# A change to a kernel

A Trainium2 kernel in Tile. Each change is traced through the code before it is run; then its result is given, and at the end why.

## The inputs

From the reference program:

~~~python
D_MODEL = 1024
BATCH = 1
SEQ = 256
DEPTH = 2
CHUNK = 128
N_SGU_GROUPS = 8
SGU_WIDTH = D_MODEL
SGU_GROUP = SGU_WIDTH // N_SGU_GROUPS
DIFF_HEAD_DIM = 64
N_DIFF_HEADS = D_MODEL // (2 * DIFF_HEAD_DIM)
DIFF_QK_WIDTH = N_DIFF_HEADS * 2 * DIFF_HEAD_DIM
DIFF_V_WIDTH = N_DIFF_HEADS * 2 * DIFF_HEAD_DIM
Q_BLOCK = 128
ROPE_THETA = 10000.0
N_BRANCH = 2
IN_WIDTH = 2 * SGU_WIDTH + 2 * DIFF_QK_WIDTH + DIFF_V_WIDTH + N_BRANCH * D_MODEL
SPLITS = [SGU_WIDTH, 2 * SGU_WIDTH, 2 * SGU_WIDTH + DIFF_QK_WIDTH,
          2 * SGU_WIDTH + 2 * DIFF_QK_WIDTH,
          2 * SGU_WIDTH + 2 * DIFF_QK_WIDTH + DIFF_V_WIDTH]
D_FF = 2816
ALPHA = (2.0 * DEPTH) ** 0.25
BETA = (8.0 * DEPTH) ** -0.25
LN_EPS = 1e-5
kernel_name = "hybrid_sgu_diffattn_macaron_deepnorm"
_drawn_inputs = setup_inputs
def setup_inputs(seed: int = 0) -> dict:
    key = jax.random.key(seed)
    ks = jax.random.split(key, 20)
    f32 = jnp.float32
    nrm = lambda k, shape, s: jax.random.normal(k, shape, f32) * s
    x = jax.random.normal(ks[0], (BATCH, SEQ, D_MODEL), f32)
    w_in = nrm(ks[1], (DEPTH, D_MODEL, IN_WIDTH), D_MODEL ** -0.5)
    gate_b = nrm(ks[2], (DEPTH, N_BRANCH, D_MODEL), 0.02)
    sgu_ln_g = 1.0 + nrm(ks[3], (DEPTH, SGU_WIDTH), 0.02)
    sgu_ln_b = nrm(ks[4], (DEPTH, SGU_WIDTH), 0.02)
    sgu_w = nrm(ks[5], (DEPTH, N_SGU_GROUPS, CHUNK, CHUNK), CHUNK ** -0.5)
    sgu_b = 1.0 + nrm(ks[6], (DEPTH, N_SGU_GROUPS, CHUNK), 0.02)
    lam = nrm(ks[7], (DEPTH, 4, DIFF_HEAD_DIM), 0.1)
    diff_ln_g = 1.0 + nrm(ks[8], (DEPTH, 2 * DIFF_HEAD_DIM), 0.02)
    w_branch = jnp.concatenate([
        nrm(ks[9], (DEPTH, 1, SGU_WIDTH, D_MODEL), BETA * SGU_WIDTH ** -0.5),
        nrm(ks[10], (DEPTH, 1, DIFF_V_WIDTH, D_MODEL), BETA * DIFF_V_WIDTH ** -0.5)], axis=1)
    w_out = nrm(ks[11], (DEPTH, D_MODEL, D_MODEL), BETA * D_MODEL ** -0.5)
    ffn_w1 = nrm(ks[12], (DEPTH, 2, D_MODEL, D_FF), D_MODEL ** -0.5)
    ffn_w3 = nrm(ks[13], (DEPTH, 2, D_MODEL, D_FF), D_MODEL ** -0.5)
    ffn_w2 = nrm(ks[14], (DEPTH, 2, D_FF, D_MODEL), BETA * D_FF ** -0.5)
    ln_g = 1.0 + nrm(ks[15], (DEPTH, 3, D_MODEL), 0.02)
    ln_b = nrm(ks[16], (DEPTH, 3, D_MODEL), 0.02)
    return {"x": x, "w_in": w_in, "gate_b": gate_b, "sgu_ln_g": sgu_ln_g,
            "sgu_ln_b": sgu_ln_b, "sgu_w": sgu_w, "sgu_b": sgu_b, "lam": lam,
            "diff_ln_g": diff_ln_g, "w_branch": w_branch, "w_out": w_out,
            "ffn_w1": ffn_w1, "ffn_w3": ffn_w3, "ffn_w2": ffn_w2,
            "ln_g": ln_g, "ln_b": ln_b}
def setup_inputs(seed=0):
    import zlib
    import numpy as np
    out = dict(_drawn_inputs(seed))
    spreads = {}
    factors = {'gate_b': 8.0,
     'sgu_ln_g': 161.768,
     'sgu_ln_b': 161.522,
     'sgu_b': 96.049,
     'lam': 3.78,
     'diff_ln_g': 33.259}
    for name, (base, spread) in spreads.items():
        noise = np.random.default_rng([zlib.crc32(name.encode()), seed]).standard_normal(out[name].shape)
        drawn = base * np.exp(spread * noise) if base else spread * noise
        out[name] = __import__('jax').numpy.asarray(drawn.astype(out[name].dtype))
    for name, factor in factors.items():
        out[name] = (out[name] * factor).astype(out[name].dtype)
    return out
~~~

## The kernel

This version passes the check below.

~~~python
import math
from contextlib import ExitStack, contextmanager, nullcontext
import numpy as np
import concourse.bass as bass
import concourse.tile as tile
from concourse import mybir
from concourse._compat import with_exitstack
from concourse.masks import make_causal_mask, make_identity
F32 = mybir.dt.float32
F32R = mybir.dt.float32r
BF16 = mybir.dt.bfloat16
I32 = mybir.dt.int32
U16 = mybir.dt.uint16
AF = mybir.ActivationFunctionType
ALU = mybir.AluOpType
AX = mybir.AxisListType
P = 128
D = 1024
T = 256
NT = T // P
KT = D // P
DEPTH = 2
DFF = 2816
FT = DFF // P
NB = 5
FB = 4 * NB
FA = FB - 4
HEADS = 8
HD = 64
GROUPS = 8
ALPHA = (2.0 * DEPTH) ** 0.25
EPS = 1e-5
CH = 2048
HC = CH // 2
NEG = -1e30
ROPE_THETA = 10000.0
STEP = 1000
WARM = 37
BIG = 3e38
RAW, HL = 4, 8
RSQRT_START = -554050368.0
def lambda_init(layer):
    return 0.8 - 0.6 * math.exp(-0.3 * layer)
@with_exitstack
def trunk(ctx, tc, x, xT, w13a, w13b, w2, wb, wqk, wa, wbr, wo, gateb, sgug, sgub, sguwT, sgubias, lam, diffg,
          lng, lnb, lngT, lnbT, cosT, sinT, out):
    nc = tc.nc
    V, A, G, PE = nc.vector, nc.scalar, nc.gpsimd, nc.tensor
    ctx.enter_context(tc.manual_schedule(engines={mybir.EngineType.PE}))
    const = ctx.enter_context(tc.tile_pool(name="const", bufs=1))
    raw_pool = ctx.enter_context(tc.tile_pool(name="raw", bufs=RAW))
    hi_pool = ctx.enter_context(tc.tile_pool(name="hi", bufs=HL))
    lo_pool = ctx.enter_context(tc.tile_pool(name="lo", bufs=HL))
    xs = ctx.enter_context(tc.tile_pool(name="xs", bufs=2))
    act = ctx.enter_context(tc.tile_pool(name="act", bufs=26))
    res = ctx.enter_context(tc.tile_pool(name="res", bufs=2))
    tmp = ctx.enter_context(tc.tile_pool(name="tmp", bufs=2))
    small = ctx.enter_context(tc.tile_pool(name="small", bufs=3))
    psum = ctx.enter_context(tc.tile_pool(name="psum", bufs=4, space=bass.MemoryType.PSUM))
    serial = [0]
    def name(s):
        serial[0] += 1
        return f"{s}_{serial[0]}"
    def bank():
        return psum.tile([P, 512], F32, tag="main", name=name("bank"))
    def side_bank():
        return psum.tile([P, 512], F32, tag="side", name=name("sbank"))
    def slots(s, n, dtype=F32):
        return [act.tile([P, 512], dtype, tag="slot", name=name(s)) for _ in range((n + 1) // 2)]
    def view(tiles, per=2):
        return lambda k: tiles[k // per][:, (k % per) * T : (k % per + 1) * T]
    def both(k):
        return x_cat[k // 4][:, k % 4]
    def parts(f):
        return (lambda k: f(k)[:, :T]), (lambda k: f(k)[:, T:])
    def t512(s, n=3):
        return tmp.tile([P, 512], F32, tag="main", name=name(s), bufs=n)
    def s512(s, n=4):
        return tmp.tile([P, 512], F32, tag="side", name=name(s), bufs=n)
    def sm(s, n, dtype=F32, bufs=2):
        return small.tile([P, n], dtype, tag=f"{s}{n}", name=name(s), bufs=bufs)
    chunk = [0]
    def step():
        chunk[0] += 1
        tc.cur_priority = chunk[0] * STEP
    tc.cur_priority = 0
    @contextmanager
    def soon():
        was = tc.cur_priority
        tc.cur_priority = max(0, was - 2 * STEP)
        yield
        tc.cur_priority = was
    clock = [0.0]
    tasks = []
    def beat(w):
        clock[0] += w
        for task in list(tasks):
            if task[0] <= clock[0]:
                turn(task)
    def turn(task):
        try:
            task[0] = clock[0] + next(task[1])
        except StopIteration:
            tasks.remove(task)
    def beside(task, delay):
        tasks.append([clock[0] + delay, task])
    def finish_tasks():
        while tasks:
            for task in list(tasks):
                turn(task)
    latest, added, emptied, silu, turned_by, loaded, spread = [None, None], [None], [None], [None], [None], [None], [None]
    def behind(ins):
        return tc.issue_after(ins) if ins is not None else nullcontext()
    def stream(src, width=CH, sub=HC, lent=(), after=(None, None)):
        step()
        raw = raw_pool.tile([P, CH], F32, tag="raw", name=name("raw"))
        loaded[0] = nc.sync.dma_start(raw[:, :width], src).ins
        out = []
        for o in range(0, width, HC):
            if o // HC in lent:
                hi, lo = ([act.tile([P, 512], F32R, tag="slot", name=name(n)) for _ in range(2)] for n in ("lhi", "llo"))
                at = [(hi[j], lo[j]) for j in range(2)]
            else:
                hi = hi_pool.tile([P, HC], F32R, tag="hi", name=name("whi"))
                lo = lo_pool.tile([P, HC], F32R, tag="lo", name=name("wlo"))
                at = [(hi[:, p : p + sub], lo[:, p : p + sub]) for p in range(0, HC, sub)]
            for p, (h, w) in zip(range(0, HC, sub), at):
                r = raw[:, o + p : o + p + sub]
                with behind(latest[0]):
                    A.activation(h, r, AF.Copy)
                with behind(after[o // HC] or latest[1]):
                    V.tensor_tensor(out=w, in0=r, in1=h.bitcast(F32), op=ALU.subtract)
            out.append((hi, lo))
        return out
    def planes(v):
        return v.bitcast(U16).rearrange("p (w c) -> p w c", w=2)
    def numbers(v):
        return v.bitcast(U16).rearrange("p (c w) -> p w c", w=2)
    def parted(src, out):
        for w in range(2):
            G.tensor_copy(out=planes(out)[:, w], in_=numbers(src)[:, w])
    def moved(src, out):
        for w in range(2):
            nc.sync.dma_start(planes(out)[:, w].rearrange("p (k t) -> p k t", t=P), planes(src)[:, w], transpose=True)
    def joined(src, out, eng):
        for w in range(2):
            eng.tensor_copy(out=numbers(out)[:, w], in_=planes(src)[:, w])
    def transposed(src, out, via, first, second, eng):
        parted(src, out)
        yield first
        with behind(loaded[0]):
            moved(out, via)
        yield second
        joined(via, out, eng)
    def split(hi, lo, src):
        a = A.activation(hi, src, AF.Copy)
        return a.ins, V.tensor_tensor(out=lo, in0=src, in1=hi.bitcast(F32), op=ALU.subtract).ins
    def rsqrt(v, eps):
        ve, y = sm("ve", 1), sm("yi", 1, I32)
        V.tensor_scalar(out=ve, in0=v, scalar1=eps, scalar2=None, op0=ALU.add)
        V.tensor_scalar(out=y, in0=ve.bitcast(I32), scalar1=-0.5, scalar2=RSQRT_START, op0=ALU.mult, op1=ALU.add)
        y = y.bitcast(F32)
        for e in (-26 / 27, -8 / 9, -2 / 3):
            a, z = sm("nwa", 1), sm("nwy", 1)
            V.tensor_scalar(out=a, in0=y, scalar1=y, scalar2=ve, op0=ALU.mult, op1=ALU.mult)
            V.tensor_scalar(out=z, in0=a, scalar1=3.0 * 2.0 ** e, scalar2=y, op0=ALU.subtract, op1=ALU.mult)
            y = z
        return y
    def rsqrt4(u, v, scale):
        ve, y = sm("ve", 4), sm("yi", 4, I32)
        with behind(added[0]):
            V.tensor_tensor(out=ve, in0=u, in1=v, op=ALU.add)
        V.tensor_scalar(out=ve, in0=ve, scalar1=scale, scalar2=None, op0=ALU.mult)
        V.tensor_scalar(out=y, in0=ve.bitcast(I32), scalar1=-0.5, scalar2=RSQRT_START, op0=ALU.mult, op1=ALU.add)
        y = y.bitcast(F32)
        for e in (-26 / 27, -8 / 9, -2 / 3):
            a, z = sm("nwa", 4), sm("nwy", 4)
            V.tensor_tensor(out=a, in0=y, in1=y, op=ALU.mult)
            V.tensor_tensor(out=a, in0=a, in1=ve, op=ALU.mult)
            V.scalar_tensor_tensor(out=z, in0=a, scalar=3.0 * 2.0 ** e, in1=y, op0=ALU.subtract, op1=ALU.mult)
            y = z
        return y
    def three(ps, xh, xl, w_hi, w_lo, start, stop):
        for n, (w, xx) in enumerate([(w_hi, xh), (w_lo, xh), (w_hi, xl)]):
            PE.matmul(ps, xx, w, start=start and n == 0, stop=stop and n == 2)
    def gemm_a2(srcs, xc, zs, rs=lambda: s512("r"), scale=1.0):
        b, got = [], []
        for src in srcs:
            got += stream(src)
            for hi, _ in got[-2:]:
                b.append(bank())
                for k in range(KT):
                    PE.matmul(b[-1], hi[:, k * P : (k + 1) * P], xc(k), start=k == 0, stop=False)
                beat(0.65)
        for n, (_, lo) in enumerate(got):
            s = slice(n % 2 * T, (n % 2 + 1) * T)
            if n % 2 == 0:
                r, z = rs(), zs(n // 2)
            for k in range(KT):
                PE.matmul(b[n][:, :T], lo[:, k * P : (k + 1) * P], xc(k)[:, :T], start=False, stop=k == KT - 1)
            emptied[0] = A.activation(r[:, s], b[n][:, T:], AF.Copy, scale=scale).ins
            if scale == 1.0:
                a = V.tensor_tensor(out=z[:, s], in0=b[n][:, :T], in1=r[:, s], op=ALU.add)
            else:
                a = V.scalar_tensor_tensor(out=z[:, s], in0=b[n][:, :T], scalar=scale, in1=r[:, s], op0=ALU.mult,
                                           op1=ALU.add)
            added[0] = a.ins
            beat(0.35)
            if n % 2:
                yield n // 2, z
    def rows_b(ps, t, k0, piece, xh, xl, kts, c0=0, n=512):
        hi, lo = piece
        for j in range(2):
            k, o = k0 + j, j * 512 + c0
            wh, wl = (w[j][:, c0 : c0 + n] if isinstance(w, list) else w[:, o : o + n] for w in (hi, lo))
            three(ps[:, :n], xh(k)[:, t * P : (t + 1) * P], xl(k)[:, t * P : (t + 1) * P], wh, wl,
                  k == 0, k == kts - 1)
        beat(n / 1024)
    def gemm_b(src, kts, xh, xl, done, tail=4, last=()):
        blocks = [[(bank(), c, n) for c, n in (last if t else ()) or ((0, 512),)] for t in range(NT)]
        held = []
        for c in range(0, kts, 4):
            nk = min(4, kts - c)
            for i, piece in enumerate(stream(src[:, c * 512 : (c + nk) * 512], nk * 512)):
                k = c + 2 * i
                if k >= kts - tail:
                    held.append((k, piece))
                    continue
                for t in range(NT):
                    for ps, o, n in blocks[t]:
                        rows_b(ps, t, k, piece, xh, xl, kts, o, n)
        for t in range(NT):
            for ps, o, n in blocks[t]:
                for k, piece in held:
                    rows_b(ps, t, k, piece, xh, xl, kts, o, n)
                done(t, ps[:, :n], o, n)
    def gemm_b2(srcs, xh, xl, done, norm=None):
        lent, after = [()] * 4, [(None, None)] * 4
        if norm:
            lent = [(0, 1), (0,), (), ()]
            after[1:3] = (None, norm.ends[0]), (norm.ends[0], norm.ends[0])
        ps = [[bank() for _ in range(2)] for _ in range(NT)]
        got = [[None] * 4 for _ in range(2)]
        for t in range(NT):
            for c in range(2):
                if norm:
                    norm.ready(t, c)
                    after[3] = [norm.xlo.get((0, 1))] * 2
                for m in range(2):
                    n = 2 * c + m
                    if t == 0:
                        got[m][2 * c : 2 * c + 2] = stream(srcs[m][:, c * CH : (c + 1) * CH], sub=512, lent=lent[n],
                                                           after=after[n])
                    for i in range(2 * c, 2 * c + 2):
                        rows_b(ps[t][m], t, 2 * i, got[m][i], xh, xl, KT)
            with behind(latest[0] if t == 0 else None):
                done(t, ps[t])
    def gemm_first(srcs, done):
        step()
        ps = [[bank() for _ in range(2)] for _ in range(NT)]
        raw = [[raw_pool.tile([P, CH], F32, tag="raw", name=name("raw")) for _ in range(2)] for _ in range(2)]
        for k0, nk in ((0, 1), (1, 1), (2, 1), (3, 1), (4, 2), (6, 2)):
            xr = slots("xraw", 2)[0][:, : nk * T]
            nc.sync.dma_start(xr, xT[:, k0 * T : (k0 + nk) * T])
            c, k = k0 // 4, k0 % 4
            if nk == 2 or k % 2 == 0:
                w = [[p.tile([P, HC], F32R, tag=n, name=name("w" + n)) for p, n in ((hi_pool, "hi"), (lo_pool, "lo"))]
                     for _ in range(2)]
            for m in range(2):
                (A if k0 + m == 0 else nc.sync).dma_start(raw[c][m][:, k * 512 : (k + nk) * 512],
                                                          srcs[m][:, k0 * 512 : (k0 + nk) * 512])
            x = x_cat[c][:, k : k + nk]
            split(x[:, :, :T], x[:, :, T:], xr.rearrange("p (k t) -> p k t", k=nk))
            ws = [[[v[:, (k + j) % 2 * 512 : (k + j) % 2 * 512 + 512] for v in w[m]] for m in range(2)]
                  for j in range(nk)]
            for j in range(nk):
                for m in range(2):
                    split(*ws[j][m], raw[c][m][:, (k + j) * 512 : (k + j + 1) * 512])
            end = k0 + nk == KT
            for ts in ((0,), (1,)) if end else ((0, 1),):
                for j in range(nk):
                    for m in range(2):
                        hi, lo = ws[j][m]
                        for y, o in ((hi, 0), (hi, T), (lo, 0)):
                            for t in ts:
                                PE.matmul(ps[t][m], x[:, j, o + t * P : o + (t + 1) * P], y,
                                          start=k0 + j == 0 and o == 0 and y is hi,
                                          stop=k0 + j == KT - 1 and y is lo)
                        beat(0.25 * len(ts))
                if end:
                    done(ts[0], ps[ts[0]])
    warm = const.tile([P, P], BF16, name="warm")
    V.memset(warm, 0.0)
    A.activation(sm("first", 1), warm[:, :1], AF.Silu)
    b = side_bank()
    for _ in range(WARM):
        PE.matmul(b[:, :P], warm, warm, start=True, stop=True)
    x_cat = [xs.tile([P, 4, 512], F32R, tag="x", name=name("x")) for _ in range(2)]
    ident = const.tile([P, P], F32, name="ident")
    make_identity(nc, ident)
    mask = const.tile([P, T], F32, name="mask")
    cos_t = const.tile([P, T], F32, name="cos_t")
    sin_t = const.tile([P, T], F32, name="sin_t")
    dgs = const.tile([P, DEPTH], F32, name="dgs")
    gbh = const.tile([P, DEPTH, 2, KT], F32, name="gbh")
    ln_g, ln_b = (const.tile([P, DEPTH, 3, KT], F32, name=n) for n in ("ln_g", "ln_b"))
    neg_lam = []
    x_tok = [res.tile([P, D], F32, tag="y", name=name("xtok")) for _ in range(NT)]
    def setup(after):
        G.memset(mask[:, :P], 0.0)
        make_causal_mask(nc, mask[:, P:], NEG)
        lam_t = s512("lam").rearrange("p (l f d) -> p l f d", l=DEPTH, f=4)
        for dst, src in ((x_tok[0], x[:P, :]), (x_tok[1], x[P:, :]), (cos_t, cosT), (sin_t, sinT), (dgs, diffg),
                         (gbh, gateb), (ln_g, lngT), (ln_b, lnbT), (lam_t, lam.partition_broadcast(P))):
            first = dst
            while len(first.shape) > 2:
                first = first[:, 0]
            V.tensor_copy(first[:, :1], after)
            G.dma_start(dst, src)
        yield 12
        with behind(added[0]):
            V.tensor_scalar(out=gbh, in0=gbh, scalar1=0.5, scalar2=None, op0=ALU.mult)
        pr = s512("lampr").rearrange("p (l f d) -> p l f d", l=DEPTH, f=4)[:, :, :2]
        for j in range(2):
            with behind(added[0]):
                V.tensor_tensor(out=pr[:, :, j], in0=lam_t[:, :, 2 * j], in1=lam_t[:, :, 2 * j + 1], op=ALU.mult)
        ls = const.tile([P, DEPTH, 2], F32, name="ls")
        V.tensor_reduce(out=ls, in_=pr, op=ALU.add, axis=AX.X)
        A.activation(ls, ls, AF.Exp)
        for l in range(DEPTH):
            nl = const.tile([P, 1], F32, name=f"neg_lam{l}")
            V.tensor_scalar(out=nl, in0=ls[:, l, 1:2], scalar1=ls[:, l, 0:1], scalar2=-lambda_init(l),
                            op0=ALU.subtract, op1=ALU.add)
            neg_lam.append(nl)
            with behind(added[0]):
                V.tensor_scalar(out=dgs[:, l : l + 1], in0=dgs[:, l : l + 1], scalar1=1.0 - lambda_init(l),
                                scalar2=None, op0=ALU.mult)
    def bc_load(src, after):
        t = res.tile([P, D], F32, tag="bc", name=name("bc"), bufs=2)
        V.tensor_copy(t[:, :1], after)
        spread[0] = G.dma_start(t, src.partition_broadcast(P)).ins
        return t
    class Norm:
        def __init__(self, l, i, scale, eps, after, last=False):
            self.scale, self.eps, self.last, self.done = scale, eps, last, set()
            self.ends, self.xlo = [None] * NT, {}
            self.gT, self.bT = (v[:, l, i] for v in (ln_g, ln_b))
            self.y = x_tok
            self.group = 256 if last else 512
            self.st = [sm("st", D // self.group * 6, bufs=2) for _ in range(NT)]
            self.g, self.b = bc_load(lng[l, i], after), bc_load(lnb[l, i], after)
            if last:
                A.activation(self.g, self.g, AF.Copy, scale=-0.5)
                self.minus = s512("minus")
                A.activation(self.minus[:, :P], ident, AF.Copy, scale=-1.0)
                self.eps_t = self.minus[:, 2 * P : 2 * P + 1]
                V.memset(self.eps_t, eps)
                with behind(silu[0]):
                    A.activation(sm("first", 1), mask[:, :1], AF.Sqrt)
            else:
                self.x = [xs.tile([P, 4, 512], F32R, tag="x", name=name("x")) for _ in range(2)]
        def part(self, t, c, ps):
            s = slice(c, c + ps.shape[1])
            with behind(self.xlo.get((0, 0))):
                V.scalar_tensor_tensor(out=self.y[t][:, s], in0=self.y[t][:, s], scalar=self.scale, in1=ps,
                                       op0=ALU.mult, op1=ALU.add)
            for o in range(s.start, s.stop, self.group):
                g = o // self.group * 6
                V.bn_stats(out=self.st[t][:, g : g + 6], in_=self.y[t][:, o : o + self.group])
            if self.last and t == NT - 1 and s.stop < D:
                V.tensor_tensor(out=self.y[t][:, s], in0=self.y[t][:, s], in1=self.g[:, s], op=ALU.mult)
        def finish(self, t, waits):
            y = self.y[t]
            mv = sm("mv", 2)
            V.bn_aggr(out=mv, in_=self.st[t])
            if not self.last:
                r = rsqrt(mv[:, 1:2], self.eps)
                for s in (slice(0, 512), slice(512, D)):
                    self.ends[t] = V.tensor_scalar(out=y[:, s], in0=y[:, s], scalar1=mv[:, 0:1], scalar2=r,
                                                   op0=ALU.subtract, op1=ALU.mult).ins
                beside(self.turned(t, waits), 0)
                return
            cuts = [slice(*c) for c in ((768, D), (512, 768), (0, 512))]
            ve, sd, r, a = (sm(n, 1) for n in ("ve", "nwy", "nwa", "nwy"))
            G.tensor_scalar(out=ve, in0=mv[:, 1:2], scalar1=self.eps, scalar2=None, op0=ALU.add)
            A.activation(sd, mv[:, 1:2], AF.Sqrt, bias=self.eps_t)
            rows = [y[:, s] for s in cuts]
            if t == NT - 1:
                rows[1:] = [side_bank()[:, : s.stop - s.start] for s in cuts[1:]]
                for b, s in zip(rows[1:], cuts[1:]):
                    PE.matmul(b, ident, y[:, s], start=True, stop=False)
                diag = self.minus[:, P : 2 * P]
                A.activation(diag, self.minus[:, :P], AF.Copy, scale=mv[:, 0:1])
                for b, s in zip(rows[1:], cuts[1:]):
                    PE.matmul(b, diag, self.g[:, s], start=False, stop=True)
            for s in cuts[: 1 if t == NT - 1 else 3]:
                V.scalar_tensor_tensor(out=y[:, s], in0=y[:, s], scalar=mv[:, 0:1], in1=self.g[:, s],
                                       op0=ALU.subtract, op1=ALU.mult)
            V.reciprocal(out=r, in_=sd)
            V.tensor_scalar(out=a, in0=r, scalar1=r, scalar2=ve, op0=ALU.mult, op1=ALU.mult)
            V.tensor_scalar(out=r, in0=a, scalar1=3.0, scalar2=r, op0=ALU.subtract, op1=ALU.mult)
            for n, (s, v) in enumerate(zip(cuts, rows)):
                V.scalar_tensor_tensor(out=y[:, s], in0=v, scalar=r, in1=self.b[:, s], op0=ALU.mult, op1=ALU.add)
                (nc.sync, A)[n % 2].dma_start(out[t * P : (t + 1) * P, s], y[:, s])
        def turned(self, t, waits):
            for h in range(2):
                yield waits[h]
                self.turn(t, h)
            yield 8
            with behind(self.xlo[1, 1]):
                for v, op in ((self.g, ALU.mult), (self.b, ALU.add)):
                    V.tensor_tensor(out=self.y[t], in0=self.y[t], in1=v, op=op)
        def ready(self, t, h):
            assert (t, h) in self.done, (t, h)
        def turn(self, t, h):
            self.done.add((t, h))
            b = side_bank()
            for k in range(4):
                PE.transpose(b[:, k * P : (k + 1) * P], self.y[t][:, h * 512 + k * P : h * 512 + (k + 1) * P], ident)
            xf = s512("xf")
            hi, lo = (self.x[h][:, :, o + t * P : o + (t + 1) * P] for o in (0, T))
            with soon():
                for k in range(4):
                    s, f = slice(k * P, (k + 1) * P), slice(h * 4 + k, h * 4 + k + 1)
                    A.activation(xf[:, s], b[:, s], AF.Identity, scale=self.gT[:, f], bias=self.bT[:, f])
                with behind((None, self.ends[1])[h] if t == 0 else None):
                    last = split(hi, lo, xf.rearrange("p (k t) -> p k t", k=4))
            self.xlo[t, h] = last[1]
            if (t, h) == (1, 1):
                latest[:] = last
        def close(self):
            nonlocal x_cat
            if not self.last:
                x_cat = self.x
            return self
    def ffn(l, f, i, norm, last=False):
        xh, xl = parts(both)
        h_hi = [act.tile([P, 512], F32R, tag="slot", name=name("hhi")) for _ in range(FT // 2)]
        h_lo = [act.tile([P, 512], F32R, tag="slot", name=name("hlo")) for _ in range(FT // 2)]
        hh, hl = view(h_hi), view(h_lo)
        def front(n, wait):
            def done(t, ps):
                pool, tag = ((act, "val"), (res, "bc"))[n % 2]
                p = pool.tile([P, D], F32, tag=tag, name=name("planes"), bufs=2).rearrange("p (w c) -> p w c", w=2)
                s = p[:, 1]
                silu[0] = A.activation(s, ps[0], AF.Silu).ins
                added[0] = V.tensor_tensor(out=s, in0=s, in1=ps[1], op=ALU.mult).ins
                beside(turned(n, t, s, p, wait[t]), 0)
                if norm is None and (n, t) == (1, 0):
                    beside(setup(s[:, :1]), 0)
            return done
        def turned(n, t, s, p, wait):
            yield from transposed(s, p[:, 0], p[:, 1], wait, 0.6, G)
            x = p[:, 0].rearrange("p (k t) -> p k t", k=4)
            yield 0.6
            for j in range(2):
                k = (n * 4 if n < NB - 1 else FT - 4) // 2 + j
                hi, lo = (v[k].rearrange("p (k t) -> p k t", k=2)[:, :, t * P : (t + 1) * P] for v in (h_hi, h_lo))
                f = x[:, 2 * j : 2 * j + 2]
                with behind(silu[0]):
                    A.activation(hi, f, AF.Copy)
                with behind(added[0]):
                    V.tensor_tensor(out=lo, in0=f, in1=hi.bitcast(F32), op=ALU.subtract)
        for n in range(NB):
            srcs = [w13b[l, f, m * NB + n] for m in range(2)]
            if n == 0 and norm is None:
                gemm_first(srcs, front(n, (10.3, 10.3)))
            else:
                gemm_b2(srcs, xh, xl, front(n, (13.3, 10.3)), norm=norm if n == 0 else None)
        for j in range(FA, FT - 4, 2):
            for m, z in gemm_a2([w13a[l, f, j - FA + m] for m in range(2)], both, lambda m: t512("silu")):
                s = z[:, :T]
                silu[0] = A.activation(s, s, AF.Silu).ins
                V.tensor_tensor(out=s, in0=s, in1=z[:, T:], op=ALU.mult)
                split(hh(j + m), hl(j + m), s)
        ln = Norm(l, i, 2.0 * ALPHA, 4.0 * EPS, s[:, :1], last)
        gemm_b(w2[l, f, 0], FT, hh, hl, lambda t, p, c, n: ln.part(t, 0, p))
        def done(t, p, c, n):
            ln.part(t, 512 + c, p)
            if c + n == 512:
                ln.finish(t, ((2, 1.5), (2, 1))[t])
        gemm_b(w2[l, f, 1], FT, hh, hl, done, tail=14, last=((0, 256), (256, 256)) if last else ())
        return ln.close()
    def mixer(l, i, norm):
        xh, xl = parts(both)
        V_, VAL_ = 0, 1
        U_, GA_, GB_ = 0, 1, 2
        val = [act.tile([P, 2, 512], F32, tag="val", name=name("val"), bufs=2) for _ in range(NT)]
        def got_val(t, ps):
            for h in range(2):
                A.activation(val[t][:, h], ps[h], AF.Copy)
        gemm_b2([wb[l, VAL_, 0], wb[l, VAL_, 1]], xh, xl, got_val, norm=norm)
        hb = slots("hb", 2 * KT, F32R)
        def rope(src, scale):
            (_, z), = gemm_a2([src], both, lambda m: slots("z", 2)[0], lambda: t512("r"), scale)
            sw, r = t512("swap"), slots("qk", 2)[0]
            for q in range(4):
                o, i = q * 32, (q ^ 1) * 32
                nc.sync.dma_start(sw[o : o + 32, :], z[i : i + 32, :])
            r3, z3, s3 = (v.rearrange("p (j t) -> p j t", j=2) for v in (r, z, sw))
            c, s = (v.unsqueeze(1).to_broadcast([P, 2, T]) for v in (cos_t, sin_t))
            V.tensor_tensor(out=r3, in0=z3, in1=c, op=ALU.mult)
            turned_by[0] = G.tensor_tensor(out=s3, in0=s3, in1=s, op=ALU.mult).ins
            def rest():
                with behind(added[0]):
                    V.tensor_tensor(out=r, in0=r, in1=sw, op=ALU.add)
                yield 0
            beside(rest(), 1.55)
            return r
        def attend(hp, qT, kT):
            mx, sums = sm("mx", 8), sm("sums", 8)
            c4 = sm("c", 4)
            rc = sm("rc", 4)
            def rows(z, m, j, o, n):
                return z[m * HD : (m + 1) * HD, j * T + o : j * T + o + n]
            def scores(t):
                nk = (t + 1) * P
                banks = [side_bank() for _ in range(2)]
                for j in range(2):
                    for m in range(2):
                        PE.matmul(banks[m][:, j * nk : (j + 1) * nk], rows(qT, m, j, t * P, P), rows(kT, m, j, 0, nk),
                                  start=True, stop=True)
                return banks
            def exps(t, banks):
                nk = (t + 1) * P
                pp = []
                for m in range(2):
                    o = m * 4 + t * 2
                    p = s512("pp", 4)[:, : 2 * nk]
                    for j in range(2):
                        s, a = slice(j * nk, (j + 1) * nk), slice(o + j, o + j + 1)
                        V.tensor_tensor_reduce(out=p[:, s], in0=banks[m][:, s], in1=mask[:, T - nk :], scale=-1.0,
                                               scalar=BIG, op0=ALU.add, op1=ALU.min, accum_out=mx[:, a])
                        A.activation(p[:, s], p[:, s], AF.Exp, bias=mx[:, a], scale=-1.0, accum_out=sums[:, a])
                    pp.append(p)
                return pp
            def less(t, pp, out):
                nk = (t + 1) * P
                for j in range(2):
                    s = slice(j * nk, (j + 1) * nk)
                    V.scalar_tensor_tensor(out=out[:, s], in0=pp[1][:, s], scalar=c4[:, t * 2 + j : t * 2 + j + 1],
                                            in1=pp[0][:, s], op0=ALU.mult, op1=ALU.add)
                return out
            banks = [scores(t) for t in (1, 0)]
            second, first = exps(1, banks[0]), exps(0, banks[1])
            V.reciprocal(out=rc, in_=sums[:, 4:])
            V.scalar_tensor_tensor(out=c4, in0=rc, scalar=neg_lam[l], in1=sums[:, :4], op0=ALU.mult, op1=ALU.mult)
            d1, d0, aT1 = (slots(n, 2)[0] for n in ("d", "d", "aT"))
            d0, aT0 = d0[:, :T], d0[:, T:]
            less(1, second, d1)
            less(0, first, d0)
            yield 2.9
            with behind(turned_by[0]):
                for d, a in ((d1, aT1), (d0, aT0)):
                    parted(d, a)
            yield 2
            for d, a in ((d1, aT1), (d0, aT0)):
                moved(a, d)
            yield 3.6
            with behind(emptied[0]):
                for d, a in ((d1, aT1), (d0, aT0)):
                    for w in range(2):
                        A.activation(numbers(a)[:, w], planes(d)[:, w], AF.Copy)
            yield 1.2
            b = side_bank()
            for j in range(2):
                h = hp * 2 + j
                v = [val[c][:, h // 4, (h % 4) * P : (h % 4 + 1) * P] for c in range(2)]
                PE.matmul(b[:, j * P : (j + 1) * P], aT0[:, j * P : (j + 1) * P], v[0], start=True, stop=True)
                for c in range(2):
                    PE.matmul(b[:, T + j * P : T + (j + 1) * P], aT1[:, (j * 2 + c) * P : (j * 2 + c + 1) * P],
                               v[c], start=c == 0, stop=c == 1)
            on = slots("on", 2)[0]
            A.activation(on, b, AF.Copy)
            ss, s2 = sm("ss", 4), sm("s2", 4)
            A.activation(s2, sums[:, :4], AF.Square, scale=(2 * HD * EPS) ** 0.5)
            for q in range(4):
                s = slice(q * P, (q + 1) * P)
                A.activation(b[:, s], b[:, s], AF.Square, accum_out=ss[:, q : q + 1])
            yield 1.2
            r = rsqrt4(s2, ss, 1.0 / (2 * HD))
            yield 0.8
            for q in range(4):
                s = slice(q * P, (q + 1) * P)
                with behind(emptied[0]):
                    A.activation(on[:, s], on[:, s], AF.Copy, scale=r[:, q : q + 1])
            yield 0.4
            onT = slots("onT", 2)[0]
            parted(on, onT)
            yield 1.6
            moved(onT, on)
            yield 2.5
            with behind(added[0]):
                joined(on, onT, V)
            yield 0.3
            dl = dgs[:, l : l + 1]
            for j in range(2):
                hi, lo = (hb[hp * 2 + j][:, o : o + T].rearrange("p (t c) -> p t c", t=NT) for o in (0, T))
                f = onT.rearrange("p (t j c) -> p j t c", t=NT, j=2)[:, j]
                with behind(emptied[0]):
                    A.activation(hi, f, AF.Copy, scale=dl)
                with behind(added[0]):
                    V.scalar_tensor_tensor(out=lo, in0=f, scalar=dl, in1=hi.bitcast(F32), op0=ALU.mult,
                                            op1=ALU.subtract)
        for hp in range(HEADS // 2):
            qT = rope(wqk[l, hp, 0], HD ** -0.5)
            kT = rope(wqk[l, hp, 1], 1.0)
            beside(attend(hp, qT, kT), 4.5 + 2.8 * hp)
        gates = []
        for br, sec in ((0, GA_), (1, GB_)):
            gt = slots("gate", KT)
            gates.append(gt)
            for c in range(KT // 2):
                (_, b), = gemm_a2([wa[l, sec, c]], both, lambda m: t512("gz"), lambda: t512("r"))
                for n in range(2):
                    s = slice(n * T, (n + 1) * T)
                    A.activation(gt[c][:, s], b[:, s], AF.Tanh, scale=0.5,
                                 bias=gbh[:, l, br, c * 2 + n : c * 2 + n + 1])
        g_bc, b_bc = (bc_load(v[l], gates[0][0][:, :1]) for v in (sgug, sgub))
        us = []
        def u_part(gps):
            for gp in gps:
                uu = slots("u", 2)[0]
                us.append(uu)
                (_, uu), = gemm_a2([wa[l, U_, gp]], both, lambda m: uu)
                A.activation(uu, uu, AF.Gelu)
        u_part((0, 1))
        vg = [act.tile([P, 2, 512], F32, tag="val", name=name("vg"), bufs=2) for _ in range(NT)]
        vst = [sm("vst", 12, bufs=2) for _ in range(NT)]
        for h in range(2):
            def got_v(t, ps, c, n):
                A.activation(vg[t][:, h], ps, AF.Gelu)
                V.bn_stats(out=vst[t][:, h * 6 : h * 6 + 6], in_=vg[t][:, h])
            gemm_b(wb[l, V_, h], KT, xh, xl, got_v)
        for t in range(NT):
            mv = sm("mv", 2)
            V.bn_aggr(out=mv, in_=vst[t])
            r = rsqrt(mv[:, 1:2], EPS)
            for h in range(2):
                s = slice(h * 512, h * 512 + 512)
                V.scalar_tensor_tensor(out=vg[t][:, h], in0=vg[t][:, h], scalar=mv[:, 0:1], in1=g_bc[:, s],
                                        op0=ALU.subtract, op1=ALU.mult)
                V.scalar_tensor_tensor(out=vg[t][:, h], in0=vg[t][:, h], scalar=r, in1=b_bc[:, s],
                                        op0=ALU.mult, op1=ALU.add)
        wsT, bsb = slots("wsT", 4), slots("bsb", 4)
        for h in range(2):
            s = slice(h * 512, h * 512 + 512)
            with behind(spread[0]):
                G.dma_start(wsT[h], sguwT[l][:, s])
            G.affine_select(out=wsT[h], in_=wsT[h], compare_op=ALU.is_ge, fill=0.0, base=0,
                            pattern=[[0, GROUPS // 2], [1, P]], channel_multiplier=-1)
            G.dma_start(bsb[h], sgubias[l][s].partition_broadcast(P))
        ha = slots("ha", 2 * KT, F32R)
        def spatial(gp):
            b = side_bank()
            for j in range(2):
                g = gp * 2 + j
                s = slice((g % 4) * P, (g % 4 + 1) * P)
                for t in range(NT):
                    PE.matmul(b[:, j * T + t * P : j * T + (t + 1) * P], vg[t][:, g // 4, s], wsT[g // 4][:, s],
                               start=True, stop=True)
            s1 = s512("sgu", 4)
            bias = bsb[gp // 2][:, (gp % 2) * T : (gp % 2 + 1) * T].rearrange("p (j t) -> p j t", j=2)
            for t in range(NT):
                V.tensor_tensor(out=s1.rearrange("p (j n t) -> p j n t", j=2, n=2)[:, :, t],
                                 in0=b.rearrange("p (j n t) -> p j n t", j=2, n=2)[:, :, t], in1=bias, op=ALU.add)
            V.tensor_tensor(out=s1, in0=s1, in1=us[gp], op=ALU.mult)
            for j in range(2):
                h = ha[gp * 2 + j]
                split(h[:, :T], h[:, T:], s1[:, j * T : (j + 1) * T])
            yield 0
        for gp in range(GROUPS // 2):
            beside(spatial(gp), 5.2 + 1.3 * gp)
        u_part((2, 3))
        def branch(br, h):
            for c in range(0, KT // 2, 2):
                for m, b in gemm_a2([wbr[l, br, c + m] for m in range(2)], lambda k: h[k], lambda m: t512("bz")):
                    g = gates[br][c + m]
                    V.scalar_tensor_tensor(out=g, in0=g, scalar=1.0, in1=b, op0=ALU.add, op1=ALU.mult)
                    yield c + m, g
        for _ in branch(1, hb):
            pass
        m_hi, m_lo = slots("mhi", KT, F32R), slots("mlo", KT, F32R)
        for c, m in branch(0, ha):
            V.tensor_tensor(out=m, in0=m, in1=gates[1][c], op=ALU.add)
            split(m_hi[c], m_lo[c], m)
        ln = Norm(l, i, 2.0 * ALPHA, 4.0 * EPS, m[:, :1])
        def done(t, ps):
            for h in range(2):
                ln.part(t, h * 512, ps[h])
            ln.finish(t, ((2, 1.5), (2, 1))[t])
        gemm_b2([wo[l, 0], wo[l, 1]], view(m_hi), view(m_lo), done)
        return ln.close()
    norm = None
    for l in range(DEPTH):
        norm = ffn(l, 0, 0, norm)
        norm = mixer(l, 1, norm)
        norm = ffn(l, 1, 2, norm, last=l == DEPTH - 1)
_INS = ["x", "xT", "w13a", "w13b", "w2", "wb", "wqk", "wa", "wbr", "wo", "gateb", "sgug", "sgub", "sguwT", "sgubias",
        "lam", "diffg", "lng", "lnb", "lngT", "lnbT", "cosT", "sinT"]
def _layout(i):
    c = np.ascontiguousarray
    L = DEPTH
    f = {k: np.asarray(v) for k, v in i.items()}
    x = f["x"].reshape(T, D)
    o = {"x": x, "xT": c(x.reshape(T, KT, P).transpose(2, 1, 0)).reshape(P, KT * T)}
    def cols(w):
        k, n = w.shape[-2:]
        w = w.reshape(*w.shape[:-2], k // P, P, n // P, P)
        a = w.ndim
        return w.transpose(*range(a - 4), a - 2, a - 3, a - 4, a - 1)
    def pairs(w):
        w = cols(w)
        lead = w.shape[:-4]
        n = w.shape[-4]
        w = w.reshape(*lead, n // 2, 2, P, KT, P)
        a = w.ndim
        return c(w.transpose(*range(a - 4), a - 3, a - 4, a - 2, a - 1)).reshape(*lead, n // 2, P, CH)
    def halves(w):
        k, n = w.shape[-2:]
        w = w.reshape(*w.shape[:-2], k // P, P, n // 512, 512)
        a = w.ndim
        w = c(w.transpose(*range(a - 4), a - 2, a - 3, a - 4, a - 1))
        return w.reshape(*w.shape[:-2], (k // P) * 512)
    w13 = f["ffn_w1"], f["ffn_w3"]
    a, b = FA * P, (FT - 4) * P
    o["w13a"] = c(np.stack([cols(w[..., a:b]) for w in w13], axis=4)).reshape(L, 2, FT - FB, P, CH)
    o["w13b"] = c(np.concatenate([halves(np.concatenate([w[..., :a], w[..., b:]], axis=-1)) for w in w13], axis=2))
    o["w2"] = halves(f["ffn_w2"])
    u, v, q, k, val, ga, gb = (f["w_in"][:, :, s * D : (s + 1) * D] for s in range(7))
    o["wb"] = np.stack([halves(w) for w in (v, val)], axis=1)
    o["wqk"] = np.stack([pairs(w) for w in (q, k)], axis=2)
    o["wa"] = np.stack([pairs(w) for w in (u, ga, gb)], axis=1)
    o["wbr"] = pairs(f["w_branch"])
    o["wo"] = halves(f["w_out"])
    o["gateb"] = c(f["gate_b"].reshape(L, 2, KT, P).transpose(3, 0, 1, 2))
    o["sgug"], o["sgub"] = f["sgu_ln_g"], f["sgu_ln_b"]
    o["sguwT"] = c(f["sgu_w"].transpose(0, 3, 1, 2)).reshape(L, P, GROUPS * P)
    o["sgubias"] = f["sgu_b"].reshape(L, GROUPS * P)
    o["lam"] = f["lam"]
    o["diffg"] = c(f["diff_ln_g"].T)
    o["lng"], o["lnb"] = f["ln_g"], f["ln_b"]
    for k in ("lng", "lnb"):
        o[k + "T"] = c(o[k].reshape(L, 3, KT, P).transpose(3, 0, 1, 2))
    inv = np.float32(ROPE_THETA) ** (-np.arange(0, HD, 2, dtype=np.float32) / np.float32(HD))
    ang = np.arange(T, dtype=np.float32)[:, None] * inv.astype(np.float32)[None, :]
    cs = np.cos(ang.astype(np.float64)).astype(np.float32).T
    sn = np.sin(ang.astype(np.float64)).astype(np.float32).T
    o["cosT"] = c(np.concatenate([cs, cs, cs, cs]))
    o["sinT"] = c(np.concatenate([-sn, sn, -sn, sn]))
    return o
def kernel(**inputs):
    import concourse.bacc as bacc
    from concourse.bass_utils import run_bass_kernel_spmd
    arrays = _layout(inputs)
    nc = bacc.Bacc("TRN2", target_bir_lowering=False, num_devices=1)
    feed, args = {}, []
    for n in _INS:
        a = np.ascontiguousarray(arrays[n])
        feed[f"in_{n}"] = a
        args.append(nc.dram_tensor(f"in_{n}", a.shape, mybir.dt.from_np(a.dtype), kind="ExternalInput").ap())
    out = nc.dram_tensor("out_x", (T, D), F32, kind="ExternalOutput").ap()
    with tile.TileContext(nc) as tc:
        trunk(tc, *args, out)
    r = run_bass_kernel_spmd(nc, [feed], core_ids=[0])
    return r.results[0]["out_x"].reshape(1, T, D)
~~~

## The check

Each version is built for the chip and then run in the instruction-level simulator with its race detector on. The run must end, and the outputs must be finite and agree with the reference within bounds. A version can fail by a data race, a semaphore race, a deadlock, NaN or inf, wrong values, a read of memory that it has not written, or a refusal by the build. The simulator fills memory that was never written with NaN and refuses most reads of bytes that still belong to an earlier tile. Tile gives a tile its slot at its first write; tiles of one tag take their slots in the order in which the code first writes them, while other ready work may be reordered; a deadlock over slots is found when the kernel is built.

## Change 1, to the kernel above

~~~diff
--- before.py
+++ after.py
@@ -561,7 +561,7 @@
                 for d, a in ((d1, aT1), (d0, aT0)):
                     for w in range(2):
                         A.activation(numbers(a)[:, w], planes(d)[:, w], AF.Copy)
-            yield 1.2
+            yield 2
             b = side_bank()
             for j in range(2):
                 h = hp * 2 + j
@@ -605,7 +605,7 @@
         for hp in range(HEADS // 2):
             qT = rope(wqk[l, hp, 0], HD ** -0.5)
             kT = rope(wqk[l, hp, 1], 1.0)
-            beside(attend(hp, qT, kT), 4.5 + 2.8 * hp)
+            beside(attend(hp, qT, kT), 4.5 + 2.3 * hp)
         gates = []
         for br, sec in ((0, GA_), (1, GB_)):
             gt = slots("gate", KT)
@@ -632,16 +632,18 @@
                 A.activation(vg[t][:, h], ps, AF.Gelu)
                 V.bn_stats(out=vst[t][:, h * 6 : h * 6 + 6], in_=vg[t][:, h])
             gemm_b(wb[l, V_, h], KT, xh, xl, got_v)
-        for t in range(NT):
-            mv = sm("mv", 2)
-            V.bn_aggr(out=mv, in_=vst[t])
-            r = rsqrt(mv[:, 1:2], EPS)
-            for h in range(2):
-                s = slice(h * 512, h * 512 + 512)
-                V.scalar_tensor_tensor(out=vg[t][:, h], in0=vg[t][:, h], scalar=mv[:, 0:1], in1=g_bc[:, s],
-                                        op0=ALU.subtract, op1=ALU.mult)
-                V.scalar_tensor_tensor(out=vg[t][:, h], in0=vg[t][:, h], scalar=r, in1=b_bc[:, s],
-                                        op0=ALU.mult, op1=ALU.add)
+        def settle():
+            for t in range(NT):
+                mv = sm("mv", 2)
+                V.bn_aggr(out=mv, in_=vst[t])
+                r = rsqrt(mv[:, 1:2], EPS)
+                for h in range(2):
+                    s = slice(h * 512, h * 512 + 512)
+                    V.scalar_tensor_tensor(out=vg[t][:, h], in0=vg[t][:, h], scalar=mv[:, 0:1], in1=g_bc[:, s],
+                                            op0=ALU.subtract, op1=ALU.mult)
+                    V.scalar_tensor_tensor(out=vg[t][:, h], in0=vg[t][:, h], scalar=r, in1=b_bc[:, s],
+                                            op0=ALU.mult, op1=ALU.add)
+                    yield 1
         wsT, bsb = slots("wsT", 4), slots("bsb", 4)
         for h in range(2):
             s = slice(h * 512, h * 512 + 512)
@@ -669,6 +671,7 @@
                 h = ha[gp * 2 + j]
                 split(h[:, :T], h[:, T:], s1[:, j * T : (j + 1) * T])
             yield 0
+        beside(settle(), 0.5)
         for gp in range(GROUPS // 2):
             beside(spatial(gp), 5.2 + 1.3 * gp)
         u_part((2, 3))
~~~

### Trace

1. Hunks in order.
 - `yield 1.2` becomes `yield 2` in `attend`, between the joining copies and the PV stage (`side_bank`, reads of `val`, `on`, `s2`, `ss`).
 - The start delay becomes `4.5 + 2.3 * hp`. This moves whole `attend` chains: tags `sums8`, `mx8`, `side`, `slot`, and the writes of `hb`.
 - The normalisation of `vg` becomes a generator `settle()` with `yield 1` after each half. It touches `mv2`, `ve1`, `yi1`, `nwa1`, `nwy1`, `vg`, `g_bc` and `b_bc`.
 - `beside(settle(), 0.5)` is queued ahead of the `spatial` tasks.

2. Clock grid. One single-source `gemm_a2` beats at +0.65, +1.30, +1.65 and +2.00. With 0 at the first rope, ropes run 0–16, gates 16–32, `u_part((0, 1))` 32–36, the two `gemm_b` calls 36–44 (0.5 per beat), `u_part((2, 3))` 44–48 and `branch(1, hb)` 48–56. `attend(hp)` is queued at 4(hp+1), so it is due at 8.5 + 6.3hp; before the change it was 8.5 + 6.8hp.

3. Do the two `sums8` slots survive the closer spacing? `sums` is read until `A.activation(s2, sums[:, :4], AF.Square, ...)` in the PV stage, so the sums of hp+2 need the slot of hp.
 - hp 0: start 8.65; then 11.65; 13.65; 17.3; PV at 19.3. Due times equal to a beat may slip by rounding, giving 20.0 at worst. hp 2 starts at 21.3, which is later.
 - hp 1: due 14.8, start 15.3; then 18.65; 20.65 or 21.3; 24.65 or 25.3; PV at 26.65, 27.3 or, with both slips, 27.65.
 - hp 3: due 27.4, start at beat 27.65.
 The worst case puts both in one beat. `for task in list(tasks)` visits hp 1 first, because it was appended first, and its PV, `s2` and squares are traced before the scores of hp 3. The margin is thin, but the order holds.

4. Side banks, four. `scores` for both t takes four, all read by `exps` in the same turn. PV takes one, with its last reader, the in-place Square, in the same turn. No side bank is held over a yield, so new interleavings cannot strand one.

5. Is `val` still released in time for `vg`, which shares its two slots? PV of hp 3 is the last reader. hp 3: 27.65; 30.65; 32.65 or 33.3; 36.5 or 37.0; PV at 38.5, 39.0 or, with every slip, 39.5. `got_v(0)` of the first half follows the beat at 39.0. Before the change PV came at 40.0, already after `got_v(0)`. Even at 39.5, what lies between on PE is row work of t = 1 into a bank already allocated, which does not need `vg`, so PV is reached. The chain is no later than before.

6. Are all `hb` tiles written before `branch(1, hb)` reads them at 48? From PV at 38.5: 40.0, 41.0, 41.5, 43.5, 46.0, then `hb` at 46.65. From PV at 39.0: 40.5, 41.5, 42.0, 44.65, 47.3, 47.65, allowing for rounding. From 39.5: 41.0, 42.0, 42.5, 44.65, 47.3, 47.65. All precede the first matmul of the branch, which is traced after beat 48.0. Earlier heads end several units sooner; hp 2 finishes near 41.

7. `slot` tiles, 26. At 27.65: six gates, two `hb`, three d/aT for each of hp 2 and hp 3, two qk and at most three on/onT, so 19. At 47.65: eight gates, eight `hb`, four `u`, two `wsT`, two `bsb`, and `onT`, which is at most 25. It fits, and `onT` then goes free.
 `spatial(0)` adds two `ha`: 8+8+4+4+2 = 26, with `us[0]` released by the multiply before the splits. Then `spatial(1)` gives 26 after `us[1]` goes, and the first `wsT` and `bsb` go after it. No excess over the pool arises.

8. Is every half of `vg` normalised before `spatial` reads it? `settle` is due at 44.5. Beats: 44.65 gives (0,0); due 45.65, at 45.65 or 46.0 (0,1); then 46.65 to 47.3 (1,0); then 47.65 to 48.65 (1,1). `spatial(0)` is due at 49.2 and runs at 49.3. It reads `vg[t][:, g // 4, s]` for both t, so it needs t = 1 half 0, traced by 47.3. `spatial(2)` at 44 + 7.8 needs half 1, traced by 48.65. Tracing order is right, and Tile orders the V writes against the PE reads.

9. Values held over yields in `settle`: `mv` and `r` are locals of the generator and live into half 1. Tag `nwy1` rotates two slots. The third `z` of t = 0 is `r`; the `rsqrt` of t = 1 takes that slot back only with its second `z`, traced after the half-1 use of `r`. Does another task take these tags meanwhile? `attend` uses `rsqrt4`, with width-4 tags; `Norm.finish`, the other user of `mv2` and `nwy1`, runs in the mixer only in the `wo` GEMM. No clash.

10. Names and sources. `vst`, `vg`, `g_bc`, `b_bc` are bound before `beside` and not rebound within the call. `h` and `s` are local to `settle`, so the later outer loops do not disturb them. `g_bc` and `b_bc` have tag `bc` with two slots; the next `bc_load` is in `Norm(l, i, ...)` after both branches, past 56. The scalar operands are the same [P, 1] SBUF values, and the Vector instructions are unchanged in form.

11. Does a PE wait on `settle` form a cycle? The V instructions wait for `vst`, the Gelu writes and the two DMAs, all traced earlier; none waits for PE work after 49.3. The matmuls of `spatial` follow work of `u_part((2, 3))` that does not need `spatial`. That stays open-ended in time only, not in order.

12. Weighing. No arithmetic changes; only trace positions do. The riskiest point is the third holder of `sums8`, hp 3 against hp 1, closed by the list order in `for task in list(tasks)`. Next is `vg` before `spatial`, closed by 48.65 against 49.3 and later. A pass is expected; the residual risk is a slot deadlock found by the build.

Verdict before the run: it passes the check (chance of passing: 88 in 100).

### Result

The version passed the check.

## Why change 1 passed

A near version read memory that it had not written, or went out of bounds:

~~~text
RuntimeError: Attempt to read data for sbuf tensor hb_315_1914 (id: 295) accessed memory that's potentially conflicting with
  - aT_558_3038 (line 69, id: 490)
~~~

From that version to this one:

~~~diff
--- before.py
+++ after.py
@@ -606,5 +606,5 @@
             qT = rope(wqk[l, hp, 0], HD ** -0.5)
             kT = rope(wqk[l, hp, 1], 1.0)
-            beside(attend(hp, qT, kT), 4.5 + 2.8 * hp)
+            beside(attend(hp, qT, kT), 4.5 + 2.3 * hp)
         gates = []
         for br, sec in ((0, GA_), (1, GB_)):
~~~

The place that broke in the near version is the last head's `hb`, which must be traced before `branch(1, hb)` reads it. Tile orders a read only against writes the code has already issued, so the beat count decides; the rule comes from the code and the message together. With 0 at the first rope, `branch(1, hb)` begins at 48.0, and its first bank takes `xc(k)` for k = 0 to 7 before the beat at 48.65.

The near version has `yield 2` with `4.5 + 2.8 * hp`. Its head 3 is due at 28.9 and runs at 29.3, 32.65, 34.65, 38.5, 40.5 (PV), 42.0, 43.0, 43.5, 45.3 and 48.0 (`joined`). The `hb` write is then due at 48.3, so it comes at 48.65, after that bank's matmuls. Its message, an `hb` read that conflicts with an `aT` tile, fits: counting the `name()` calls in order, `hb_315` is `hb[6]`, the first of head 3's two and the first one unwritten, over bytes last held by head 3's own `aT_558`.

The line `beside(attend(hp, qT, kT), 4.5 + 2.3 * hp)` makes head 3 due at 27.4. It runs at 27.65, 30.65, 32.65, 36.5, 38.5, 40.0, 41.0, 41.5, 43.5 and 46.0, and writes `hb` at 46.65. The original kernel, with `yield 1.2` and 2.8, wrote it at 47.65. The longer yield used up that margin and the smaller factor restores it.

On a chip. No chip run of this version is shown, and a pass in the simulator leaves that open.

The trace in hindsight. Step 6 decided it: it checks the `hb` writes of head 3 against the start of the branch at 48, and its main path to 46.65 recounts correctly.

False numbers, and one omission:
- Step 6, "42.0, 44.65, 47.3, 47.65" on the path from 39.0: 42.0 + 1.6 = 43.6, and 44.0 is a beat, so it runs 44.0, 46.65, 47.3.
- Step 7, "six gates" at 27.65: gates finish every 2.0 from 18, so five are written.
- Step 7, "8+8+4+4+2 = 26, with `us[0]` released": three `u` then remain, giving 25.
- Step 12 leaves the `hb` writes out of its list of risks, although the near version broke there.

The pass settles the slot-deadlock doubt for the build.

To carry over. When a delayed task produces tiles that later straight-line code reads, and a yield or start delay changes, recount the last head's beats up to its final write and compare that with the beat at which the reader is first traced.
